# A change to a kernel

A Trainium2 kernel in raw Bass. Each change is traced through the code before it is run; then its result is given, and at the end why.

## The inputs

From the reference program:

~~~python
D_MODEL = 1024
BATCH = 1
SEQ = 512
DEPTH = 1
CHUNK = 64
Q_BLOCK = 128
EPS = 1e-6
D_MIX = D_MODEL
M_HEADS = 4
M_WIDTH = D_MIX // 2
M_HEAD_DIM = M_WIDTH // M_HEADS
CONV_WIDTH = 4
A_HEADS = 4
A_WIDTH = D_MIX - M_WIDTH
A_HEAD_DIM = A_WIDTH // A_HEADS
A_QK_DIM = A_HEAD_DIM // 2
IN_SIZES = (2 * M_WIDTH, M_WIDTH, M_WIDTH, M_HEADS, M_HEADS, A_WIDTH, A_WIDTH, A_WIDTH)
IN_COLS = sum(IN_SIZES)
IN_SPLITS = tuple(int(s) for s in np.cumsum(IN_SIZES)[:-1])
N_GROUPS = 4
EXPERTS_PER_GROUP = 8
N_EXPERTS = N_GROUPS * EXPERTS_PER_GROUP
TOP_K = 2
D_EXPERT = D_MODEL // 2
MOE_BLOCK = 256
PLE_DIM = 256
MIX_WIDTH = D_MODEL
POOL_WIDTH = MIX_WIDTH // 2
POOL_WINDOWS = (2, 4, 8, 16)
N_POOL_GROUPS = len(POOL_WINDOWS)
POOL_GROUP = POOL_WIDTH // N_POOL_GROUPS
HEAD_DIM = 64
ATTN_WIDTH = MIX_WIDTH - POOL_WIDTH
N_Q_HEADS = ATTN_WIDTH // HEAD_DIM
N_KV_HEADS = 2
GQA_GROUP = N_Q_HEADS // N_KV_HEADS
KV_WIDTH = N_KV_HEADS * HEAD_DIM
WINDOW = 128
BLOCK = 128
def setup_inputs(seed=0):
    out = dict(first_inputs(seed))
    for name, value in second_inputs(seed + 1).items():
        if name != "x":
            out[name + "_2"] = value
    return out
def setup_inputs(seed=0):
    import zlib
    import numpy as np
    out = dict(_drawn_inputs(seed))
    spreads = {}
    factors = {'norm1_w': 2.843,
     'b_igate': 64.0,
     'conv_b': 4.494,
     'm_norm_w': 3.349,
     'q_norm_w': 5.755,
     'k_norm_w': 4.75,
     'lambda_q1': 5.272,
     'a_norm_w': 3.881,
     'norm2_w': 3.847,
     'b_group': 6.177,
     'b_expert': 4.472,
     'attn_sinks_2': 200.0,
     'ln1_b_2': 2.889,
     'ln2_b_2': 3.154,
     'b_ple_gate_2': 8.0}
    for name, (base, spread) in spreads.items():
        noise = np.random.default_rng([zlib.crc32(name.encode()), seed]).standard_normal(out[name].shape)
        drawn = base * np.exp(spread * noise) if base else spread * noise
        out[name] = __import__('jax').numpy.asarray(drawn.astype(out[name].dtype))
    for name, factor in factors.items():
        out[name] = (out[name] * factor).astype(out[name].dtype)
    return out
~~~

## The kernel

This version passes the check below. Parts that the changes do not touch are left out, as marked.

~~~python
from contextlib import ExitStack
import numpy as np
import concourse.bass as bass
from concourse import mybir
F32 = mybir.dt.float32
BF16 = mybir.dt.bfloat16
F32R = mybir.dt.float32r
I32 = mybir.dt.int32
ALU = mybir.AluOpType
ACT = mybir.ActivationFunctionType
AX = mybir.AxisListType.X
P = 128
T = 512
D = 1024
TT = T // P
DT = D // P
RING = 6
UNIT = 4096
NEG = -1e30
EPS = 1e-6
LN_EPS = 1e-5
HEADS = 4
HD = 128
QK = 64
LAMBDA_INIT = 0.8 - 0.6
NE = 32
NG = 4
EG = NE // NG
FT = 4
BLK = 64
PER_EXPERT_MAX = -(-T // BLK)
BLOCKS_MAX = 2 * T // BLK + NE
BLOCKS_HELD = BLOCKS_MAX + PER_EXPERT_MAX + 2
NO_ROW = 2 * T
W2_HEADS = 8
PAIRS = W2_HEADS // 2
WINDOW = 128
POOL_STEP = 3
FFT = 4 * D // P
POOL_WINDOWS = (2, 4, 8, 16)
ALPHA = 2.0 ** 0.25
C_MQ, C_MK, C_MV, C_MO, C_GATES, C_AQ, C_AK, C_AV = 0, 512, 1024, 1536, 2048, 2056, 2568, 3080
R_N1, R_N2, R_CB, R_CW, R_MN, R_AN, R_PS, R_QN, R_KN = 0, 8, 16, 24, 56, 57, 58, 62, 63
N_PARAMS = 64
N_CONSTS2 = 24
N_SMALL = 17
N_CONSTS = 15
UNITS_1 = ["mq", "mk", "mo", "aq", "ak", "av", "mv", "out0", "out1"]
FF_UNITS = [f"{u}{4 * h + n}" for h in range(2) for u in ("up", "down") for n in range(4)]
SPLIT_2 = FF_UNITS + ["gate0", "gate1"]
UNITS_2 = ["q2", "kv2", "pool2", "mix0", "mix1"] + FF_UNITS + ["gate0", "gate1", "ple"]
DMAS_OF = {"q2": 8, "mix0": 3, "mix1": 3}
SECOND = len(UNITS_1) + 3 * NE
RAW_SLOTS = (2, 3, 4)
HI_SLOTS = (0, 1)
X_SLOT = 5
SPLIT_1 = UNITS_1[:7]
ROOTS = ([("n1", t) for t in range(TT)] + [("aq", t) for t in range(TT)]
         + [("ak", t) for t in range(TT)]
         + [(k, t) for t in range(TT) for k in ("fd", "fm")] + [("n2", t) for t in range(TT)]
         + [("l1", t) for t in range(TT)] + [("l2", t) for t in range(TT)])
ITEMS = [(i, h, kind) for i in range(TT) for h in range(HEADS) for kind in "dm"]
FIN_STEP = 13
BANKS = {"d": (2, 3, 6, 7), "m": (4, 5, 1, 0)}
def build(nc, A, out):
    ctx = ExitStack()
    def sb(name, shape, dt=F32):
        return ctx.enter_context(nc.sbuf_tensor(name, shape, dt))
    def sem(name):
        return ctx.enter_context(nc.semaphore(name))
    with ctx:
        base = -(-nc.sbuf_base // 32) * 32
        ring = sb("ring", [P, RING, UNIT])
        X = sb("X", [P, TT, D])
        HT = sb("HT", [P, DT, T])
        M = sb("M", [P, 17920])
        def as_r(name, a, *shape):
            return nc.alloc_sbuf_tensor_at(name, [P] + list(shape), F32R, offset=base + 4 * a)
        HT_AT = RING * UNIT + TT * D
        M_AT = HT_AT + DT * T
        ring_r = [as_r(f"ring_r{s}", s * UNIT, UNIT) for s in range(RING)]
        ident = sb("ident", [P, P])
        identb = sb("identb", [P, P], BF16)
# ... lines 84 to 105 left out
        def m(a, *shape):
            v = M[:, a:a + int(np.prod(shape))]
            if len(shape) == 2:
                v = v.rearrange("p (a b) -> p a b", a=shape[0])
            if len(shape) == 3:
                v = v.rearrange("p (a b c) -> p a b c", a=shape[0], b=shape[1])
            return v
        MV, MO = m(0, TT, 512), m(2048, TT, 512)
        QA, KA, AV = m(4096, HEADS, T), m(6144, HEADS, T), m(8192, TT, 512)
        MIXA = m(10240, HEADS, T)
        JUNK3 = m(15872, 2, D)
        JUNK2 = m(0, 2, D)
        PROWS = m(12288, P)[0:N_PARAMS]
        EE = m(12288, 2, 512)
        AD, ATD = m(13312, 512), m(13824, 512)
        DD, AM, ATM = m(14336, 512), m(14848, 512), m(15360, 512)
        ND, SQD, NM, SQM = m(15872, 512), m(16384, 512), m(16896, 512), m(17408, 512)
        RI, RF, RT, RB, RR, RM, REM = (m(14336 + 512 * k, T)[0:HEADS] for k in range(7))
        GTOK = m(13312, TT, 8)
        LAMIN = m(13376, 4, QK)[0:1]
        LAMP = m(13632, 2 * QK)[0:1]
        IOS, ROWV = m(10112, BLK).bitcast(I32), m(10176, 2 * TT)
        POS1H, BLK1H, BLKV = m(10240, 2 * TT, BLK), m(10752, 2 * TT, BLOCKS_HELD), m(11264, 2 * TT, BLOCKS_HELD)
        ROWF, HALF2 = m(15360, BLOCKS_HELD)[0:BLK], m(15424, BLOCKS_HELD)[0:BLK]
        QKM = X[:, :, :].rearrange("p t d -> p (t d)").rearrange("p (c t) -> p c t", c=8)
        HN = m(4096, TT, D)
        WR = m(8192, DT, NG + NE)
        BR = m(8480, NG + NE)
        SQS = (SQD, SQM)
        UPPER, ONESB = m(8576, P // 2).bitcast(BF16), m(8640, P // 2).bitcast(BF16)
        LG = m(8704, TT, NG + NE)
# ... lines 137 to 139 left out
        OHS = m(9440, TT * NE // 2).bitcast(BF16).rearrange("p (t e) -> p t e", t=TT)
        NB, BEF = m(9568, NE), m(9600, NE)
        TH = m(9632, NE * (PER_EXPERT_MAX - 1))
        IOG, IO8 = m(9856, TT * NG), m(9872, TT * EG)
        IOG4, IO88 = m(9856, TT, NG), m(9872, TT, EG)
        RS = m(9904, 8, TT)
        P2, DM = m(9936, TT), m(9940, TT)
        RANK = m(9952, TT + 1, NE)
        XG, GAIN2 = m(0, D)[0:BLK], m(1024, D)
        XTS = as_r("XTS", M_AT + 1536, DT, 2, BLK)
        YB = m(2560, 2, 512)[0:BLK]
        SG, HIDG = m(3584, FT, BLK), m(3840, FT, BLK)
        ids = m(15232, 2 * BLOCKS_HELD)[0:BLK].bitcast(I32).rearrange("p (n o) -> p n o", o=2)
        SUM2 = m(14592, 2 * BLK)
        HIDS = as_r("HIDS", M_AT + 14720, 2, FT, BLK)
        GUS = m(15872, 2, 512)
        HI = [as_r(f"hi{u}", a, UNIT) for u, a in enumerate((HT_AT, M_AT + UNIT, M_AT + 2 * UNIT))]
        YG = m(4096, 2, TT, D)
        BM = m(12288, W2_HEADS, 2 * P)
        DISTI = m(14336, 2 * P)
        Q2, K2, V2, U2, DP = m(0, PAIRS, T), m(2048, T), m(2560, TT, P), m(3072, 4, T), m(5120, 4, T)
        MIX2 = m(7168, DT, T)
        PW = m(11264, 2, T)
        SC2 = m(14336, 3, 2 * 2 * P).rearrange("p n (a k) -> p n a k", a=2)
        PT2 = m(15872, 2, 512)
        ATS = [as_r(f"ats{k}", M_AT + 8192 * k, FFT // 2, T) for k in range(2)]
        SQR = m(16384, 2, T)
        split_hi = [ring_r[k] for k in HI_SLOTS]
        HTS = [v[:, :].rearrange("p (k t) -> p k t", k=DT) for v in (ring_r[X_SLOT], HI[0])]
# ... lines 169 to 171 left out
        PIN = HT[:, 6:8, :].rearrange("p a b -> p (a b)").rearrange("p (t c) -> p t c", t=TT)
        PET = m(16384, 2, T)
        H5 = m(12288, DT, T)
        H5S = [as_r(f"h5s{k}", M_AT + a, DT, T) for k, a in enumerate((0, 12288))]
        GT = m(4096, 2, 512)
        OUT2 = m(8192, TT, D)
        ps = ctx.enter_context(nc.psum_tensor("ps", [P, 8, 512], F32))
        h_rows = nc.dram_tensor("h_rows", [T, D], F32, kind="Internal").ap()
        results = nc.dram_tensor("results", [NO_ROW, D], F32, kind="Internal").ap()
# ... lines 181 to 211 left out
        oh_ready = sem("oh_ready")
        tab_ready = sem("tab_ready")
        slots_hot = sem("slots_hot")
        idx_kept = [sem(f"idx_kept{k}") for k in range(2)]
        waits_met = sem("waits_met")
        ids_ready = sem("ids_ready")
        rows_in = sem("rows_in")
        xt_full = sem("xt_full")
        xt_hi = sem("xt_hi")
        xt_lo = sem("xt_lo")
        w_hi = sem("w_hi")
        w_lo = sem("w_lo")
        gate_raw_used = sem("gate_raw_used")
        up_raw_used = sem("up_raw_used")
# ... lines 226 to 228 left out
        gu_out = sem("gu_out")
        sum_full = sem("sum_full")
        sg_ready = sem("sg_ready")
        hid_gated = sem("hid_gated")
        hid_hi = sem("hid_hi")
        hid_ready = sem("hid_ready")
        y_full = sem("y_full")
# ... lines 236 to 265 left out
        last_turn = {}
        def open_turn(pe, key, bank):
            turn[key] = (bank, turns_of[bank])
            if turns_of[bank]:
                pe.wait_ge(empty[bank], turns_of[bank])
            turns_of[bank] += 1
            return ps[:, bank, :]
        def fill_turn(ins, key):
            ins.then_inc(full[turn[key][0]], 1)
        def filled(eng, key):
            eng.wait_ge(full[turn[key][0]], turn[key][1] + 1)
            return ps[:, turn[key][0], :]
        def leave(ins, key):
            ins.then_inc(empty[turn[key][0]], 1)
        def left(eng, key):
            eng.wait_ge(empty[turn[key][0]], turn[key][1] + 1)
# ... lines 282 to 301 left out
        def unit(pe, u):
            pe.wait_ge(slot_in[place[u][0]], place[u][1])
            return ring[:, place[u][0], :]
        def raw_loads(e, odd, s):
            return (e - odd) * 8 + (expert_base[s] + 16)
        def expert_slots(odd):
            return [(len(UNITS_1) + 3 * odd + k) % RING for k in range(3)]
        def each_expert(eng, work):
            def one(e, odd, ahead):
                before = eng.value_load(tab[0:1, 0, bass.ds(e, 1)], min_val=0, max_val=BLOCKS_MAX)
                extra = eng.value_load(tab[0:1, 1, bass.ds(e, 1)], min_val=0, max_val=PER_EXPERT_MAX - 1)
                with eng.If(extra > 0):
                    with eng.Fori(0, extra) as j:
                        work(e, before + j, odd, False, False)
                work(e, before + extra, odd, True, ahead)
            with eng.Fori(0, NE // 2 - 1) as ii:
                for odd in range(2):
                    one(2 * ii + odd, odd, True)
            one(NE - 2, 0, True)
            one(NE - 1, 1, False)
        def root(name, t):
            return ROOTS.index((name, t))
        def used_up(eng, u):
            if u in last_turn:
                filled(eng, last_turn[u])
            else:
                eng.wait_ge(unit_used, units_counted.index(u) + 1)
        units_counted = [u for u in FF_UNITS if u[:-1] == "down" and u not in ("down3", "down7")]
        def until(eng, s, value):
            eng.wait_ge(s, value)
            eng.sem_inc(waits_met, 1)
        block = ctx.enter_context(nc.Block())
        @block.tensor
        def _(pe):
            def transposes(key, bank, src, n, width=P, idn=None):
                o = open_turn(pe, key, bank)
                idn = ident[:, :] if idn is None else idn
                for c in range(n):
                    ins = pe.transpose(o[:, c * width:(c + 1) * width], src[:, c * P:(c + 1) * P], idn)
                fill_turn(ins, key)
# ... lines 342 to 408 left out
            def scores(n):
                i, h, kind = ITEMS[n]
                W = (i + 1) * P
# ... lines 412 to 434 left out
            def turned(n):
                i, h, kind = ITEMS[n]
                if kind == "d":
                    pe.wait_ge(ad_ready, n // 2 + 1)
                else:
                    left(pe, ("S", n, 1))
                transposes(("AT", n), BANKS[kind][2], AD if kind == "d" else AM, i + 1)
# ... lines 442 to 456 left out
            def final(i):
                left(pe, ("O", i, "d"))
                pe.wait_ge(fin_ready, i + 1)
                for kind in "dm":
                    transposes(("F", i, kind), BANKS[kind][2], ND if kind == "d" else NM, HEADS)
# ... lines 462 to 490 left out
            E = NG + NE
# ... lines 492 to 510 left out
            def turn_rows(g):
                until(pe, rows_in, g * 16 + 16)
                for k in range(DT):
                    ins = pe.transpose(ps[:, 6, k * BLK:(k + 1) * BLK], XG[:, k * P:(k + 1) * P], ident[0:BLK, 0:BLK])
                ins.then_inc(xt_full, 1)
            def expert_block(e, g, odd, last, ahead):
                raw = expert_slots(odd)
                def product(u, part):
                    until(pe, w_lo if part else w_hi, e * 6 + (2 * u + 2))
                    w = (ring_r[raw[u]] if part else HI[u])[:, :].rearrange("p (k c) -> p k c", k=DT)
                    for k in range(DT):
                        ins = pe.matmul(ps[:, u, :], XTS[:, k, :, :].rearrange("p s b -> p (s b)"), w[:, k, :],
                                        start=(part == 1 and k == 0), stop=(part == 0 and k == DT - 1))
                    return ins
                def summed(u):
                    until(pe, gu_out, g * 2 + (u + 1))
                    for f in range(FT):
                        ins = pe.matmul(ps[:, 2 + u, f * BLK:(f + 1) * BLK], GUS[:, u, f * P:(f + 1) * P],
                                        SUM2[:, 0:BLK], start=True, stop=True)
                    ins.then_inc(sum_full, 1)
                until(pe, xt_lo, g + 1)
                product(0, 1).then_inc(gate_raw_used, 1)
                product(0, 0).then_inc(gate_full, 1)
                product(1, 1).then_inc(up_raw_used, 1)
                product(1, 0).then_inc(up_full, 1)
                summed(0)
                summed(1)
                turn_rows(g + 1)
                until(pe, y_left, g * 2 + 1)
                until(pe, w_lo, e * 6 + 6)
                until(pe, hid_hi, g + 1)
                w_rest = ring_r[raw[2]][:, :].rearrange("p (k c) -> p k c", k=FT)
                w_top = HI[2][:, :].rearrange("p (k c) -> p k c", k=FT)
                for c in range(2):
                    for f in range(FT):
                        ins = pe.matmul(ps[0:BLK, 4 + c, :], HIDS[:, 0, f, :], w_rest[:, f, c * 512:(c + 1) * 512],
                                        start=(f == 0), stop=False)
                ins.then_inc(down_raw_used, 1)
                until(pe, hid_ready, g + 1)
                for c in range(2):
                    for a in range(2):
                        for f in range(FT):
                            ins = pe.matmul(ps[0:BLK, 4 + c, :], HIDS[:, a, f, :], w_top[:, f, c * 512:(c + 1) * 512],
                                            start=False, stop=(a == 1 and f == FT - 1))
                    ins.then_inc(y_full, 1)
            pe.wait_ge(tab_ready, 1)
# ... lines 557 to 585 left out
            def pooled(n):
                for q in range(POOL_STEP * n, min(POOL_STEP * (n + 1), 4 * DT)):
                    c, k = divmod(q, DT)
                    if q == 0:
                        unit(pe, "pool2")
                    w = ring[:, place["pool2"][0], :].rearrange("p (k c) -> p k c", k=DT)
                    if k == 0:
                        open_turn(pe, ("u2", c), c % 2)
                    ins = pe.matmul(ps[:, c % 2, :], w[:, k, c * P:(c + 1) * P], HT[:, k, :],
                                    start=(k == 0), stop=(k == DT - 1))
                    if k == DT - 1:
                        fill_turn(ins, ("u2", c))
            last_turn["pool2"] = ("u2", 3)
            def scores2(n):
                i, j = divmod(n, PAIRS)
                lo = P if i == 0 else 0
                for a in range(2):
                    r = slice(a * QK, (a + 1) * QK)
                    o = open_turn(pe, ("S2", n, a), 2 + 2 * (n % 2) + a)
                    fill_turn(pe.matmul(o[:, lo:2 * P], Q2[r, j, i * P:(i + 1) * P],
                                        K2[r, (i - 1) * P + lo:(i + 1) * P], start=True, stop=True),
                              ("S2", n, a))
            def turned2(n):
                i, j = divmod(n, PAIRS)
                pe.wait_ge(pr2_ready, 2 * n + 2)
                o = open_turn(pe, ("PT", n), 6)
                for a in range(2):
                    for b in range(1 if i == 0 else 0, 2):
                        ins = pe.transpose(o[:, (2 * a + b) * P:(2 * a + b + 1) * P],
                                           SC2[:, n % 3, a, b * P:(b + 1) * P], ident[:, :])
                fill_turn(ins, ("PT", n))
# ... lines 617 to 669 left out
            for j, u in enumerate(FF_UNITS):
# ... lines 671 to 692 left out
                if n % 4 == 0:
                    for t in range(TT):
                        for c in range(2):
                            open_turn(pe, ("dn", half_, t, c), 2 * t + c)
                    pe.wait_ge(at_ready, 16 * half_ + 16)
                pe.wait_ge(ff_w_hi, j + 1)
                pe.wait_ge(ff_w_lo, j + 1)
                def products(t, c):
                    for i, (a, b) in enumerate(((0, 0), (1, 0), (0, 1))):
                        for k in range(4):
                            ins = pe.matmul(ps[:, 2 * t + c, :], ATS[a][:, 4 * (n % 4) + k, t * P:(t + 1) * P],
                                            w[b][:, k, c * 512:(c + 1) * 512], start=(n % 4 == 0 and i == 0 and k == 0),
                                            stop=(n % 4 == 3 and i == 2 and k == 3))
                    return ins
# ... lines 707 to 749 left out
                def put(d, src):
                    sp.dma_start(d, src).then_inc(slot_in[s], 16)
                def columns(w, a, n):
                    return w[:, a:a + n].rearrange("(k p) c -> p k c", p=P)
# ... lines 754 to 782 left out
            def load_expert(e, odd):
                for s, w, k in zip(expert_slots(odd), ("w_gate", "w_up", "w_down"), (DT, DT, FT)):
                    src = A[w][0, bass.ds(e, 1)].rearrange("e (p k) c -> p (e k) c", p=P)
                    yield s, ring[:, s, :].rearrange("p (k c) -> p k c", k=k), src
            def small(dst, src, s=small_in):
                sp.dma_start(dst, src).then_inc(s, 16)
            def row(name, q):
                return A[name][0].rearrange("(q c) -> q c", q=q)
# ... lines 791 to 817 left out
            def freed(e, k):
                end = sp.value_load(tab[0:1, 0, bass.ds(e + 1, 1)], min_val=1, max_val=BLOCKS_MAX)
                sp.wait_ge((gate_raw_used, up_raw_used, down_raw_used)[k], end)
# ... lines 821 to 842 left out
        def _(pool):
            made = [0]
            def const(ins, wait=False):
                ins.then_inc(consts, 1)
                made[0] += 1
                if wait:
                    pool.wait_ge(consts, made[0])
            def select(t, pattern, base, mult, op, fill, wait=False):
                const(pool.affine_select(out=t, in_=t, pattern=pattern, base=base, channel_multiplier=mult,
                                         compare_op=op, fill=fill), wait)
# ... lines 853 to 869 left out
            def roots(names, width):
                for nm in names:
                    r = root(*nm)
                    pool.wait_ge(ms_ready, r + 1)
                    pool.tensor_tensor(rsv[:, r, 0:width], msv[:, r, 0:width], half[:, 0:width],
                                       ALU.pow).then_inc(root_done, 1)
# ... lines 876 to 914 left out
            def pick(k, g):
                pool.tensor_copy(idx[:, k, :], ids[:, bass.ds(g, 1), k]).then_inc(idx_kept[k], 1)
            def gather_rows():
                pool.indirect_dma_start(
                    out=XG, out_offset=None, in_=h_rows,
                    in_offset=bass.IndirectOffsetOnAxis(idx[:, 0, 0:1], 0),
                    bounds_check=T - 1, oob_is_err=False).then_inc(rows_in, 16)
            def scatter_results():
                pool.indirect_dma_start(
                    out=results, out_offset=bass.IndirectOffsetOnAxis(idx[:, 1, 0:1], 0),
                    in_=YB.rearrange("p c n -> p (c n)"), in_offset=None,
                    bounds_check=NO_ROW - 1, oob_is_err=False).then_inc(y_out, 16)
            def move_rows(e, g, odd, last, ahead):
                until(pool, y_left, g * 2 + 1)
                scatter_results()
                until(pool, xt_full, g + 2)
                pick(0, g + 2)
                until(pool, idx_kept[0], g + 3)
                gather_rows()
                until(pool, y_out, g * 16 + 16)
                pick(1, g)
                until(pool, idx_kept[1], g + 1)
            pool.wait_ge(idx_kept[0], 1)
            gather_rows()
            pool.wait_ge(ids_ready, 1)
            pool.wait_ge(xt_full, 1)
            pick(0, 1)
            pool.wait_ge(idx_kept[0], 2)
            gather_rows()
            each_expert(pool, move_rows)
            blocks = pool.value_load(tab[0:1, 0, NE:NE + 1], min_val=0, max_val=BLOCKS_MAX)
            until(pool, y_left, blocks * 2 + 1)
            scatter_results()
            done = [0]
            def step(ins, wait=True):
                ins.then_inc(pool_step, 1)
                done[0] += 1
                if wait:
                    pool.wait_ge(pool_step, done[0])
            for g, w in enumerate(POOL_WINDOWS):
                left(pool, ("u2", g))
                src, k, sh = U2[:, g, :], 0, 1
                while sh < w:
                    dst = PW[:, k, :]
                    step(pool.tensor_copy(dst[:, 0:sh], src[:, 0:sh]), False)
                    step(pool.tensor_tensor(dst[:, sh:T], src[:, sh:T], src[:, 0:T - sh], ALU.add))
                    src, k, sh = dst, 1 - k, 2 * sh
                dst = PW[:, k, :]
                step(pool.tensor_tensor(dst[:, 0:w], src[:, 0:w], inv16[:, 0:w], ALU.mult), False)
                step(pool.tensor_scalar(dst[:, w:T], src[:, w:T], 1.0 / w, None, ALU.mult))
                pool.tensor_tensor(DP[:, g, :], dst, U2[:, g, :], ALU.subtract).then_inc(pool_ready, 1)
                pool.wait_ge(pool_ready, g + 1)
            roots([("l1", t) for t in range(TT)] + [("l2", t) for t in range(TT)], 1)
            for t in range(TT):
                for c in range(2):
                    left(pool, ("h5", t, c))
                    a = (slice(None), slice(4 * c, 4 * c + 4), slice(t * P, (t + 1) * P))
                    pool.tensor_tensor(H5S[1][a], H5[a], H5S[0][a].bitcast(F32), ALU.subtract).then_inc(h5_lo, 1)
        @block.scalar
        def _(act):
            xt = A["x"][0].rearrange("(t p) c -> p t c", p=P)
            def small(dst, src, s):
                act.dma_start(dst, src).then_inc(s, 16)
# ... lines 978 to 984 left out
            def unit_hi(units, j, before, s_hi):
                if before:
                    used_up(act, before)
                s, loads = place[units[j]]
                act.wait_ge(slot_in[s], loads)
                act.activation(split_hi[j % 2][:, :], ring[:, s, :], ACT.Copy).then_inc(s_hi, 1)
            def hi_1(j):
                unit_hi(SPLIT_1, j, SPLIT_1[j - 2] if j >= 2 else None, w1_hi)
            hi_1(0)
            for t in range(TT):
                if t < TT - 1:
                    act.wait_ge(gates_read, t + 1)
                else:
                    filled(act, "gates")
                act.activation(HTS[0][:, :, t * P:(t + 1) * P], HT[:, :, t * P:(t + 1) * P], ACT.Copy).then_inc(x1_hi, 1)
            hi_1(1)
            filled(act, "lam")
            leave(act.activation(lamc[:, 0:2], ps[:, 7, 0:2], ACT.Exp), "lam")
            def silu(c):
                left(act, ("mq", c) if c < 4 else ("mk", c - 4))
                act.activation(QKM[:, c, :], EE[:, c % 2, :], ACT.Silu).then_inc(silu_done, 1)
# ... lines 1006 to 1058 left out
            def finals(i):
                act.activation(SQD, filled(act, ("O", i, "d")), ACT.Square).then_inc(fin_sq, 1)
                act.wait_ge(fin_in, i + 1)
                act.activation(SQM, NM, ACT.Square).then_inc(fin_sq, 1)
            def final_out(i):
                for kind, dst, gain in (("d", MIXA, R_AN), ("m", HT, R_MN)):
                    key = ("F", i, kind)
                    q = filled(act, key).rearrange("p (h t) -> p h t", h=HEADS)
                    leave(act.activation(dst[:, 0:HEADS, i * P:(i + 1) * P], q, ACT.Copy, scale=prm[:, gain:gain + 1]), key)
            for n in range(len(ITEMS) + 1):
                if n < len(ITEMS):
                    exps(n)
                if n >= 2 and ITEMS[n - 2][2] == "d":
                    key, W = ("AT", n - 2), (ITEMS[n - 2][0] + 1) * P
                    leave(act.activation(ATD[:, 0:W], filled(act, key)[:, 0:W], ACT.Copy), key)
                if n >= 9 and (n - 9) % 8 == 0:
                    finals((n - 9) // 8)
                if n >= FIN_STEP and (n - FIN_STEP) % 8 == 0:
                    final_out((n - FIN_STEP) // 8)
            finals(TT - 1)
# ... lines 1079 to 1093 left out
                act.wait_ge(hn_ready, t + 1)
                act.dma_start(h_rows[t * P:(t + 1) * P, :], HN[:, t, :]).then_inc(h_out, 16)
            act.wait_ge(r_dve, 1)
            act.activation(EXPG, D4, ACT.Exp).then_inc(r_act, 1)
            act.wait_ge(r_dve, 2)
            act.activation(P2, DM, ACT.Exp).then_inc(r_act, 1)
            def weights_hi(e, u, half_, odd):
                s = expert_slots(odd)[u]
                if half_ == 0:
                    act.wait_ge(slot_in[s], raw_loads(e, odd, s))
                c = slice(half_ * UNIT // 2, (half_ + 1) * UNIT // 2)
                act.activation(HI[u][:, c], ring[:, s, c], ACT.Copy).then_inc(w_hi, 1)
            def rows_hi(g):
                act.wait_ge(xt_full, g + 1)
                act.activation(XTS[:, :, 0, :], ps[:, 6, :].rearrange("p (k b) -> p k b", k=DT), ACT.Copy).then_inc(xt_hi, 1)
            def block_act(e, g, odd, last, ahead):
                def gate_or_up(u):
                    act.wait_ge((gate_full, up_full)[u], g + 1)
                    act.activation(GUS[:, u, :].rearrange("r (f p) -> r f p", f=FT),
                                   ps[:, u, :].rearrange("r (p f) -> r f p", f=FT), ACT.Copy).then_inc(gu_out, 1)
                gate_or_up(0)
                if ahead:
                    weights_hi(e + 1, 0, 0, 1 - odd)
                gate_or_up(1)
                act.wait_ge(sum_full, g * 2 + 1)
                act.activation(SG, ps[:, 2, 0:FT * BLK].rearrange("p (f b) -> p f b", f=FT),
                               ACT.Silu).then_inc(sg_ready, 1)
                act.wait_ge(hid_gated, g + 1)
                act.activation(HIDS[:, 0, :, :], HIDG, ACT.Copy).then_inc(hid_hi, 1)
                rows_hi(g + 1)
                if ahead:
                    weights_hi(e + 1, 0, 1, 1 - odd)
                    weights_hi(e + 1, 1, 0, 1 - odd)
                    weights_hi(e + 1, 1, 1, 1 - odd)
                act.wait_ge(y_out, g * 16 + 16)
                for c in range(2):
                    act.wait_ge(y_full, g * 2 + (c + 1))
                    act.activation(YB[:, c, :], ps[0:BLK, 4 + c, :], ACT.Copy).then_inc(y_left, 1)
                if ahead:
                    for half_ in range(2):
                        weights_hi(e + 1, 2, half_, 1 - odd)
            filled(act, "route")
            act.wait_ge(h_out, 16 * TT)
            for u in range(3):
                if u == 2:
                    filled(act, "slots")
                for half_ in range(2):
                    weights_hi(0, u, half_, 0)
            act.wait_ge(tab_ready, 1)
            rows_hi(0)
            act.preload_act_table(ACT.Silu)
            each_expert(act, block_act)
            blocks = act.value_load(tab[0:1, 0, NE:NE + 1], min_val=0, max_val=BLOCKS_MAX)
            act.wait_ge(y_out, blocks * 16 + 16)
# ... lines 1148 to 1151 left out
            for t in range(TT):
                leave(act.activation(HT[:, 0:4, t * P:(t + 1) * P],
                                     filled(act, ("x3", t, 0)).rearrange("p (k t) -> p k t", k=4), ACT.Copy), ("x3", t, 0))
            act.dma_start(WP2, A["w_pool_2"][0].rearrange("g c d -> c g d")).then_inc(wp_in, 16)
            for n in range(PAIRS):
                leave(act.activation(Q2[:, n, :], filled(act, ("q2", n)), ACT.Copy), ("q2", n))
            leave(act.activation(K2, filled(act, "k2"), ACT.Copy), "k2")
            leave(act.activation(V2, filled(act, "v2").rearrange("p (t d) -> p t d", t=TT), ACT.Copy), "v2")
            def pt_out(n):
                lo = 1 if n < PAIRS else 0
                dst, src = (v.rearrange("p (a b q) -> p a b q", a=2, b=2)[:, :, lo:2, :]
                            for v in (PT2[:, n % 2, :], filled(act, ("PT", n))))
                leave(act.activation(dst, src, ACT.Copy), ("PT", n))
            for n in range(19):
                if n < 16:
# ... lines 1167 to 1175 left out
                for c in range(4):
                    if n == (DT * c + DT - 1) // POOL_STEP + 1:
                        leave(act.activation(U2[:, c, :], filled(act, ("u2", c)), ACT.Copy), ("u2", c))
                if n >= 6 and (n - 6) % 4 == 0:
                    i = (n - 6) // 4
# ... lines 1181 to 1186 left out
            def ff_unit_hi(j):
                unit_hi(SPLIT_2, j, FF_UNITS[j - 2] if j >= 2 else f"mix{j}", ff_w_hi)
            ff_unit_hi(0)
            for t in range(TT):
                for c in range(2):
                    act.activation(HTS[0][:, 4 * c:4 * c + 4, t * P:(t + 1) * P],
                                   filled(act, ("h1", t, c)).rearrange("p (k t) -> p k t", k=4), ACT.Copy).then_inc(h1_hi, 1)
            for j, u in enumerate(FF_UNITS):
                ff_unit_hi(j + 1)
                if u[:-1] == "up":
                    for f in range(4 * int(u[-1]), 4 * int(u[-1]) + 4):
# ... lines 1198 to 1200 left out
                        act.wait_ge(sqr_ready, f + 1)
                        act.activation(ATS[0][:, f % 16, :], SQR[:, f % 2, :], ACT.Copy).then_inc(at_hi, 1)
                if u == "up7":
                    for dst, nm in ((LNG2, "ln2_g_2"), (LNB2, "ln2_b_2"), (BG, "b_ple_gate_2")):
# ... lines 1205 to 1222 left out
        def _(vec):
            steps = [0]
            def step(ins):
                ins.then_inc(dve_step, 1)
                steps[0] += 1
                vec.wait_ge(dve_step, steps[0])
            def mean_square(r, src, n, width=1, eps=EPS):
                vec.tensor_scalar(msv[:, r, 0:width], src, 1.0 / n, eps, ALU.mult, ALU.add).then_inc(ms_ready, 1)
            def rooted(r):
                vec.wait_ge(root_done, r + 1)
                return rsv[:, r, :]
            vec.wait_ge(consts, N_CONSTS)
            step(vec.reciprocal(inv16[:, :], inv16[:, :]))
            def ms1(t):
                vec.wait_ge(sumsq, t + 1)
                mean_square(t, st[:, t:t + 1], D)
# ... lines 1239 to 1247 left out
            def gained(key, t, c, first):
                w = prm[:, first + 4 * c:first + 4 * c + 4].unsqueeze(2).to_broadcast([P, 4, P])
                leave(vec.tensor_tensor(HT[:, 4 * c:4 * c + 4, t * P:(t + 1) * P],
                                        filled(vec, key).rearrange("p (k t) -> p k t", k=4), w, ALU.mult), key)
# ... lines 1252 to 1258 left out
            def unit_lo(units, j, s_hi, s_lo):
                s = place[units[j]][0]
                vec.wait_ge(s_hi, j + 1)
                vec.tensor_tensor(ring_r[s][:, :], ring[:, s, :], split_hi[j % 2][:, :].bitcast(F32),
                                  ALU.subtract).then_inc(s_lo, 1)
            def lo_1(j):
                unit_lo(SPLIT_1, j, w1_hi, w1_lo)
# ... lines 1266 to 1275 left out
            def conv(c):
                key = ("mq", c) if c < 4 else ("mk", c - 4)
                p, e = filled(vec, key), EE[:, c % 2, :]
                if c >= 2:
                    vec.wait_ge(silu_done, c - 1)
                w = [prm[:, R_CW + 8 * j + c:R_CW + 8 * j + c + 1] for j in range(4)]
                step(vec.tensor_scalar(e, p, w[3], prm[:, R_CB + c:R_CB + c + 1], ALU.mult, ALU.add))
                for s in (1, 2, 3):
                    ins = vec.scalar_tensor_tensor(out=e[:, s:T], in0=p[:, 0:T - s], scalar=w[3 - s], in1=e[:, s:T],
                                                   op0=ALU.mult, op1=ALU.add)
                    step(ins) if s < 3 else leave(ins, key)
# ... lines 1287 to 1338 left out
            def maximum(n):
                i, h, _ = ITEMS[n]
                k, W = n // 2, (i + 1) * P
                b = 16 + 8 * (k % 2)
                if h == 0 and i:
                    filled(vec, ("S", n - 1, 0))
                    vec.tensor_scalar(wrow[:, 0:i * P], wrow[:, 0:i * P], rg[:, 7 + i:8 + i], None, ALU.add).then_inc(w_ready, 1)
                filled(vec, ("S", n, 0))
                filled(vec, ("S", n, 1))
                step(vec.tensor_reduce(st[:, b:b + 2], ps[:, 2:4, 0:W], AX, ALU.max))
                vec.tensor_scalar(st[:, b + 2:b + 4], st[:, b:b + 2], -QK ** -0.5, None, ALU.mult).then_inc(nmax_ready, 1)
            def decayed(n):
                i, h, _ = ITEMS[n]
                W = (i + 1) * P
                left(vec, ("S", n, 0))
                if n >= 2:
                    filled(vec, ("AT", n - 2))
                d = 64 + 4 * (i % 2) + h
                leave(vec.tensor_tensor_reduce(AM[:, 0:W], filled(vec, ("S", n, 1))[:, 0:W], DD[:, 0:W], HD ** -0.5, 0.0,
                                               ALU.mult, ALU.add, st[:, d:d + 1]), ("S", n, 1))
# ... lines 1359 to 1372 left out
            def at_out(n):
                key, W = ("AT", n), (ITEMS[n][0] + 1) * P
                leave(vec.tensor_copy(ATM[:, 0:W], filled(vec, key)[:, 0:W]), key)
            def heads_of(v):
                return v.rearrange("p (h d) -> p h d", h=HEADS)
# ... lines 1378 to 1418 left out
            def ms2(t):
                vec.wait_ge(sumsq, TT + 8 + t + 1)
                mean_square(root("n2", t), st[:, 4 + t:5 + t], D)
# ... lines 1422 to 1436 left out
            def over(v, *shape):
                return v.to_broadcast([P] + list(shape))
            E = NG + NE
# ... lines 1440 to 1446 left out
            def first_of(dst, hit, iota, n):
                step(vec.scalar_tensor_tensor(out=C8[:, :, 0:n], in0=hit, scalar=-100.0, in1=iota, op0=ALU.mult, op1=ALU.add))
                step(vec.tensor_reduce(RS[:, 1, :], C8[:, :, 0:n], AX, ALU.min))
                step(vec.tensor_tensor(dst, C8[:, :, 0:n], over(RS[:, 1, :].unsqueeze(2), TT, n), ALU.is_equal))
# ... lines 1451 to 1497 left out
            leave(vec.tensor_scalar(ROWF, filled(vec, "slots")[0:BLK, 0:BLOCKS_HELD], float(NO_ROW), None, ALU.add), "slots")
            left(vec, "slots")
            step(vec.tensor_scalar(HALF2, ROWF, float(T), -float(T), ALU.is_ge, ALU.mult))
            vec.tensor_tensor(idx[:, 0, :], ROWF[:, 0:1], HALF2[:, 0:1], ALU.add).then_inc(idx_kept[0], 1)
            step(vec.tensor_copy(ids[:, :, 1], ROWF))
            vec.tensor_tensor(ids[:, :, 0], ROWF, HALF2, ALU.add).then_inc(ids_ready, 1)
            def weights_lo(e, u, odd, half_):
                s = expert_slots(odd)[u]
                c = slice(half_ * UNIT // 2, (half_ + 1) * UNIT // 2)
                vec.wait_ge(w_hi, e * 6 + (2 * u + half_ + 1))
                vec.tensor_tensor(ring_r[s][:, c], ring[:, s, c], HI[u][:, c].bitcast(F32),
                                  ALU.subtract).then_inc(w_lo, 1)
            def rows_lo(g):
                vec.wait_ge(xt_hi, g + 1)
                vec.tensor_tensor(XTS[:, :, 1, :], ps[:, 6, :].rearrange("p (k b) -> p k b", k=DT),
                                  XTS[:, :, 0, :].bitcast(F32), ALU.subtract).then_inc(xt_lo, 1)
            def block_vec(e, g, odd, last, ahead):
                if ahead:
                    weights_lo(e + 1, 0, 1 - odd, 0)
                vec.wait_ge(sg_ready, g + 1)
                vec.wait_ge(sum_full, g * 2 + 2)
                vec.tensor_tensor(HIDG, SG, ps[:, 3, 0:FT * BLK].rearrange("p (f b) -> p f b", f=FT),
                                  ALU.mult).then_inc(hid_gated, 1)
                vec.wait_ge(hid_hi, g + 1)
                vec.tensor_tensor(HIDS[:, 1, :, :], HIDG, HIDS[:, 0, :, :].bitcast(F32), ALU.subtract).then_inc(hid_ready, 1)
                rows_lo(g + 1)
                if ahead:
                    weights_lo(e + 1, 0, 1 - odd, 1)
                    for u in range(1, 3):
                        for half_ in range(2):
                            weights_lo(e + 1, u, 1 - odd, half_)
            for half_ in range(2):
                weights_lo(0, 0, 0, half_)
            rows_lo(0)
            for u in range(1, 3):
                for half_ in range(2):
                    weights_lo(0, u, 0, half_)
            each_expert(vec, block_vec)
            for t in range(TT):
                vec.wait_ge(yg_in[t], 32)
                step(vec.scalar_tensor_tensor(out=X[:, t, :], in0=YG[:, 0, t, :], scalar=wts[:, 0, t:t + 1], in1=X[:, t, :],
                                              op0=ALU.mult, op1=ALU.add))
                vec.scalar_tensor_tensor(out=X[:, t, :], in0=YG[:, 1, t, :], scalar=wts[:, 1, t:t + 1], in1=X[:, t, :],
# ... lines 1541 to 1562 left out
            def probabilities(n):
                lo, b = (P if n < PAIRS else 0), 32 + 8 * (n % 3)
                vec.wait_ge(exp2, 3 * n + 3)
                step(vec.tensor_tensor(st[:, b + 4:b + 6], st[:, b + 4:b + 6], st[:, b + 6:b + 8], ALU.add))
                step(vec.reciprocal(st[:, b + 4:b + 6], st[:, b + 4:b + 6]))
                for a in range(2):
                    vec.tensor_scalar(SC2[:, n % 3, a, lo:], SC2[:, n % 3, a, lo:], st[:, b + 4 + a:b + 5 + a], None,
                                      ALU.mult).then_inc(pr2_ready, 1)
# ... lines 1571 to 1575 left out
            def residual(c, t, key, scale=ALPHA):
                s = slice(c * 512, (c + 1) * 512)
                leave(vec.scalar_tensor_tensor(out=X[:, t, s], in0=X[:, t, s], scalar=scale, in1=filled(vec, key),
                                               op0=ALU.mult, op1=ALU.add), key)
            def ln_stats(name, t, key):
                b = 48 + 2 * t
                for c in range(2):
                    left(vec, ("o2", c, t) if key == "o2" else ("dn", 1, t, c))
                for c in range(2):
                    step(vec.bn_stats(bn[:, c, :], X[:, t, c * 512:(c + 1) * 512]))
                step(vec.bn_aggr(st[:, b:b + 2], bn[:, :, :].rearrange("p a b -> p (a b)")))
                mean_square(root(name, t), st[:, b + 1:b + 2], 1, 1, LN_EPS)
            def ln_apply(name, t, g, b_):
                b = 48 + 2 * t
                step(vec.tensor_scalar(X[:, t, :], X[:, t, :], st[:, b:b + 1], rooted(root(name, t))[:, 0:1],
                                       ALU.subtract, ALU.mult))
                step(vec.tensor_tensor(X[:, t, :], X[:, t, :], g, ALU.mult))
                vec.tensor_tensor(X[:, t, :], X[:, t, :], b_, ALU.add).then_inc(ln_ready, 1)
            def ff_unit_lo(j):
                unit_lo(SPLIT_2, j, ff_w_hi, ff_w_lo)
# ... lines 1596 to 1633 left out
            def gate_in_(n):
                c, t = divmod(n, TT)
                if n >= 2:
                    vec.wait_ge(out_ready, n - 1)
                leave(vec.tensor_tensor(GT[:, n % 2, :], filled(vec, ("gt", n)), BG[:, c * 512:(c + 1) * 512], ALU.add), ("gt", n))
# ... lines 1639 to 1649 left out
_OUT = (1, T, D)
def kernel(**inputs):
# ... lines 1652 to 1655 left out
    for name, value in inputs.items():
        a = np.ascontiguousarray(value)
        arrays[f"in_{name}"] = a
        args[name] = nc.dram_tensor(f"in_{name}", a.shape, mybir.dt.from_np(a.dtype), kind="ExternalInput").ap()
    out = nc.dram_tensor("result", _OUT, F32, kind="ExternalOutput").ap()
# ... lines 1661 to 1664 left out
~~~

## The check

Each version is built for the chip and then run in the instruction-level simulator with its race detector on. The run must end, and the outputs must be finite and agree with the reference within bounds. A version can fail by a data race, a semaphore race, a deadlock, NaN or inf, wrong values, a read of memory that it has not written, or a refusal by the build. The simulator fills memory that was never written with NaN and refuses most reads of bytes that still belong to an earlier tile. The race detector takes semaphore waits and drains, with what follows from them, as order. Queue order serves between TensorE's matmuls and transposes, except in the row-tile case below; on another engine it does not order a compute instruction's write after an earlier compute instruction's read, whatever the distance. It also counts as data races, when nothing orders them, two engines on one PSUM bank and 32-partition quadrant, reads included; two matmuls from different row tiles of one tiling mode into one bank and quadrant; and two Pool instructions in which different Q7 cores both read or both write the same 16 partitions, the cores being counted from each operand's start partition. A wait on an engine's compute instruction covers its earlier compute instructions. Most reads of SBUF or PSUM bytes last written under another tensor's name are refused, padding included.

## Change 1, to the kernel above

~~~diff
--- before.py
+++ after.py
@@ -61,6 +61,8 @@
          + [("l1", t) for t in range(TT)] + [("l2", t) for t in range(TT)])
 ITEMS = [(i, h, kind) for i in range(TT) for h in range(HEADS) for kind in "dm"]
 FIN_STEP = 13
+PARTS = [(0, 0, UNIT // 2), (0, UNIT // 2, 3 * UNIT // 4), (0, 3 * UNIT // 4, UNIT),
+         (1, 0, UNIT // 2), (1, UNIT // 2, UNIT), (2, 0, UNIT // 2), (2, UNIT // 2, UNIT)]
 BANKS = {"d": (2, 3, 6, 7), "m": (4, 5, 1, 0)}
 def build(nc, A, out):
     ctx = ExitStack()
@@ -126,6 +128,7 @@
         LAMP = m(13632, 2 * QK)[0:1]
         IOS, ROWV = m(10112, BLK).bitcast(I32), m(10176, 2 * TT)
         POS1H, BLK1H, BLKV = m(10240, 2 * TT, BLK), m(10752, 2 * TT, BLOCKS_HELD), m(11264, 2 * TT, BLOCKS_HELD)
+        ASKED = m(15488, 1)[0:1]
         ROWF, HALF2 = m(15360, BLOCKS_HELD)[0:BLK], m(15424, BLOCKS_HELD)[0:BLK]
         QKM = X[:, :, :].rearrange("p t d -> p (t d)").rearrange("p (c t) -> p c t", c=8)
         HN = m(4096, TT, D)
@@ -215,6 +218,7 @@
         idx_kept = [sem(f"idx_kept{k}") for k in range(2)]
         waits_met = sem("waits_met")
         ids_ready = sem("ids_ready")
+        rows_asked = sem("rows_asked")
         rows_in = sem("rows_in")
         xt_full = sem("xt_full")
         xt_hi = sem("xt_hi")
@@ -516,7 +520,7 @@
             def expert_block(e, g, odd, last, ahead):
                 raw = expert_slots(odd)
                 def product(u, part):
-                    until(pe, w_lo if part else w_hi, e * 6 + (2 * u + 2))
+                    until(pe, w_lo if part else w_hi, e * 7 + (2 * u + 3))
                     w = (ring_r[raw[u]] if part else HI[u])[:, :].rearrange("p (k c) -> p k c", k=DT)
                     for k in range(DT):
                         ins = pe.matmul(ps[:, u, :], XTS[:, k, :, :].rearrange("p s b -> p (s b)"), w[:, k, :],
@@ -525,8 +529,11 @@
                 def summed(u):
                     until(pe, gu_out, g * 2 + (u + 1))
                     for f in range(FT):
-                        ins = pe.matmul(ps[:, 2 + u, f * BLK:(f + 1) * BLK], GUS[:, u, f * P:(f + 1) * P],
+                        bank = 7 if u == 1 and f >= 2 else 2 + u
+                        ins = pe.matmul(ps[:, bank, f * BLK:(f + 1) * BLK], GUS[:, u, f * P:(f + 1) * P],
                                         SUM2[:, 0:BLK], start=True, stop=True)
+                        if u == 1 and f == 1:
+                            ins.then_inc(sum_full, 1)
                     ins.then_inc(sum_full, 1)
                 until(pe, xt_lo, g + 1)
                 product(0, 1).then_inc(gate_raw_used, 1)
@@ -537,14 +544,15 @@
                 summed(1)
                 turn_rows(g + 1)
                 until(pe, y_left, g * 2 + 1)
-                until(pe, w_lo, e * 6 + 6)
-                until(pe, hid_hi, g + 1)
+                until(pe, w_lo, e * 7 + 7)
                 w_rest = ring_r[raw[2]][:, :].rearrange("p (k c) -> p k c", k=FT)
                 w_top = HI[2][:, :].rearrange("p (k c) -> p k c", k=FT)
-                for c in range(2):
-                    for f in range(FT):
-                        ins = pe.matmul(ps[0:BLK, 4 + c, :], HIDS[:, 0, f, :], w_rest[:, f, c * 512:(c + 1) * 512],
-                                        start=(f == 0), stop=False)
+                for pair in range(2):
+                    until(pe, hid_hi, g * 2 + (pair + 1))
+                    for c in range(2):
+                        for f in (2 * pair, 2 * pair + 1):
+                            ins = pe.matmul(ps[0:BLK, 4 + c, :], HIDS[:, 0, f, :], w_rest[:, f, c * 512:(c + 1) * 512],
+                                            start=(f == 0), stop=False)
                 ins.then_inc(down_raw_used, 1)
                 until(pe, hid_ready, g + 1)
                 for c in range(2):
@@ -936,6 +944,7 @@
                 until(pool, idx_kept[1], g + 1)
             pool.wait_ge(idx_kept[0], 1)
             gather_rows()
+            pool.memset(ASKED, 0.0).then_inc(rows_asked, 1)
             pool.wait_ge(ids_ready, 1)
             pool.wait_ge(xt_full, 1)
             pick(0, 1)
@@ -1097,11 +1106,11 @@
             act.activation(EXPG, D4, ACT.Exp).then_inc(r_act, 1)
             act.wait_ge(r_dve, 2)
             act.activation(P2, DM, ACT.Exp).then_inc(r_act, 1)
-            def weights_hi(e, u, half_, odd):
-                s = expert_slots(odd)[u]
-                if half_ == 0:
+            def weights_hi(e, part, odd):
+                u, a, b = PARTS[part]
+                s, c = expert_slots(odd)[u], slice(a, b)
+                if a == 0:
                     act.wait_ge(slot_in[s], raw_loads(e, odd, s))
-                c = slice(half_ * UNIT // 2, (half_ + 1) * UNIT // 2)
                 act.activation(HI[u][:, c], ring[:, s, c], ACT.Copy).then_inc(w_hi, 1)
             def rows_hi(g):
                 act.wait_ge(xt_full, g + 1)
@@ -1113,32 +1122,34 @@
                                    ps[:, u, :].rearrange("r (p f) -> r f p", f=FT), ACT.Copy).then_inc(gu_out, 1)
                 gate_or_up(0)
                 if ahead:
-                    weights_hi(e + 1, 0, 0, 1 - odd)
+                    weights_hi(e + 1, 0, 1 - odd)
                 gate_or_up(1)
-                act.wait_ge(sum_full, g * 2 + 1)
+                act.wait_ge(sum_full, g * 3 + 1)
                 act.activation(SG, ps[:, 2, 0:FT * BLK].rearrange("p (f b) -> p f b", f=FT),
                                ACT.Silu).then_inc(sg_ready, 1)
-                act.wait_ge(hid_gated, g + 1)
-                act.activation(HIDS[:, 0, :, :], HIDG, ACT.Copy).then_inc(hid_hi, 1)
+                if ahead:
+                    weights_hi(e + 1, 1, 1 - odd)
+                for pair in range(2):
+                    act.wait_ge(hid_gated, g * 2 + (pair + 1))
+                    f = slice(2 * pair, 2 * pair + 2)
+                    act.activation(HIDS[:, 0, f, :], HIDG[:, f, :], ACT.Copy).then_inc(hid_hi, 1)
                 rows_hi(g + 1)
                 if ahead:
-                    weights_hi(e + 1, 0, 1, 1 - odd)
-                    weights_hi(e + 1, 1, 0, 1 - odd)
-                    weights_hi(e + 1, 1, 1, 1 - odd)
+                    for part in range(2, 5):
+                        weights_hi(e + 1, part, 1 - odd)
                 act.wait_ge(y_out, g * 16 + 16)
                 for c in range(2):
                     act.wait_ge(y_full, g * 2 + (c + 1))
                     act.activation(YB[:, c, :], ps[0:BLK, 4 + c, :], ACT.Copy).then_inc(y_left, 1)
                 if ahead:
-                    for half_ in range(2):
-                        weights_hi(e + 1, 2, half_, 1 - odd)
+                    for part in range(5, 7):
+                        weights_hi(e + 1, part, 1 - odd)
             filled(act, "route")
             act.wait_ge(h_out, 16 * TT)
-            for u in range(3):
-                if u == 2:
+            for part in range(7):
+                if part == 5:
                     filled(act, "slots")
-                for half_ in range(2):
-                    weights_hi(0, u, half_, 0)
+                weights_hi(0, part, 0)
             act.wait_ge(tab_ready, 1)
             rows_hi(0)
             act.preload_act_table(ACT.Silu)
@@ -1501,10 +1512,10 @@
             vec.tensor_tensor(idx[:, 0, :], ROWF[:, 0:1], HALF2[:, 0:1], ALU.add).then_inc(idx_kept[0], 1)
             step(vec.tensor_copy(ids[:, :, 1], ROWF))
             vec.tensor_tensor(ids[:, :, 0], ROWF, HALF2, ALU.add).then_inc(ids_ready, 1)
-            def weights_lo(e, u, odd, half_):
-                s = expert_slots(odd)[u]
-                c = slice(half_ * UNIT // 2, (half_ + 1) * UNIT // 2)
-                vec.wait_ge(w_hi, e * 6 + (2 * u + half_ + 1))
+            def weights_lo(e, part, odd):
+                u, a, b = PARTS[part]
+                s, c = expert_slots(odd)[u], slice(a, b)
+                vec.wait_ge(w_hi, e * 7 + (part + 1))
                 vec.tensor_tensor(ring_r[s][:, c], ring[:, s, c], HI[u][:, c].bitcast(F32),
                                   ALU.subtract).then_inc(w_lo, 1)
             def rows_lo(g):
@@ -1513,25 +1524,26 @@
                                   XTS[:, :, 0, :].bitcast(F32), ALU.subtract).then_inc(xt_lo, 1)
             def block_vec(e, g, odd, last, ahead):
                 if ahead:
-                    weights_lo(e + 1, 0, 1 - odd, 0)
+                    weights_lo(e + 1, 0, 1 - odd)
                 vec.wait_ge(sg_ready, g + 1)
-                vec.wait_ge(sum_full, g * 2 + 2)
-                vec.tensor_tensor(HIDG, SG, ps[:, 3, 0:FT * BLK].rearrange("p (f b) -> p f b", f=FT),
-                                  ALU.mult).then_inc(hid_gated, 1)
-                vec.wait_ge(hid_hi, g + 1)
+                for pair in range(2):
+                    vec.wait_ge(sum_full, g * 3 + (pair + 2))
+                    f = slice(2 * pair, 2 * pair + 2)
+                    vec.tensor_tensor(HIDG[:, f, :], SG[:, f, :],
+                                      ps[:, (3, 7)[pair], 0:FT * BLK].rearrange("p (f b) -> p f b", f=FT)[:, f, :],
+                                      ALU.mult).then_inc(hid_gated, 1)
+                vec.wait_ge(hid_hi, g * 2 + 2)
                 vec.tensor_tensor(HIDS[:, 1, :, :], HIDG, HIDS[:, 0, :, :].bitcast(F32), ALU.subtract).then_inc(hid_ready, 1)
                 rows_lo(g + 1)
                 if ahead:
-                    weights_lo(e + 1, 0, 1 - odd, 1)
-                    for u in range(1, 3):
-                        for half_ in range(2):
-                            weights_lo(e + 1, u, 1 - odd, half_)
-            for half_ in range(2):
-                weights_lo(0, 0, 0, half_)
+                    for part in range(1, 7):
+                        weights_lo(e + 1, part, 1 - odd)
+            vec.wait_ge(rows_asked, 1)
+            for part in range(3):
+                weights_lo(0, part, 0)
             rows_lo(0)
-            for u in range(1, 3):
-                for half_ in range(2):
-                    weights_lo(0, u, 0, half_)
+            for part in range(3, 7):
+                weights_lo(0, part, 0)
             each_expert(vec, block_vec)
             for t in range(TT):
                 vec.wait_ge(yg_in[t], 32)
~~~

### Trace

1. Hunks in order.
   - `PARTS`: seven column ranges. Unit 0 gets 0–2048, 2048–3072, 3072–4096; units 1 and 2 get halves.
   - `ASKED = m(15488, 1)[0:1]`: one float on partition 0 of M. New semaphore `rows_asked`.
   - `product`: the threshold becomes `e * 7 + (2 * u + 3)`.
   - `summed(1)`: f = 2, 3 go to bank 7, and `sum_full` rises three times per block.
   - Down product: the `hid_hi` wait is split by pair, the loops are reordered, and the `w_lo` target is `e * 7 + 7`.
   - Pool: `memset(ASKED)` after the first gather.
   - ACT: `weights_hi` takes a part; part 1 moves ahead of the `HIDS` copy, which becomes two copies.
   - ACT start-up: parts 0–6, with `slots` awaited at part 5.
   - DVE: `weights_lo` by part, `HIDG` in two multiplies, and a `rows_asked` wait before part 0.

2. Weight counts. ACT raises `w_hi` in the order 0..6 at start-up. In an `ahead` block its order is part 0, part 1, `range(2, 5)`, `range(5, 7)`, again 0..6. DVE runs `weights_lo` parts 0–2 and 3–6 at start-up, then 0 and `range(1, 7)`, with `vec.wait_ge(w_hi, e * 7 + (part + 1))`. For e = 0, `product(0, ·)` needs 3 (parts 0–2, all of unit 0), `product(1, ·)` needs 5, and down needs 7. For e = 1 these are 10, 12 and 14; for e = 31 they are 220, 222 and 224, and 7 × 32 = 224. The counts agree.

3. Does each unit still wait for its load? `if a == 0` is true for parts 0, 3 and 5, the first of each unit, and later parts follow in ACT's queue. No load wait was lost. At start-up, part 5 is the first to write `HI[2]` at M 8192–12288, where `BLKV` and `POS1H` lie, and `filled(act, "slots")` still stands before it.

4. Part 1 is now written right after Silu. Can it overwrite `HI[0]` columns 2048–3072 still in use? Readers are PE's `product(0, 0)` and DVE's `weights_lo(e, 1)`. In the same block `gate_or_up(0)` waits `gate_full` at g+1, which that product's last matmul raises. The PE had also waited `w_lo` at 7e+3, covering DVE's reads of unit 0. Parts 3 and 4 follow `up_full`; parts 5 and 6 follow both `y_full` waits, with `w_lo` at 7e+7 before them. All three units are protected.

5. In-place remainder: DVE writes `ring_r[s][:, c]` where ACT reads `ring[:, s, c]`. The `w_hi` wait for that exact part orders it, and PE reads of `ring_r` follow `w_lo` for the complete unit. Different parts do not overlap in columns, so reading part 2 as `ring` while part 1 carries the `ring_r` name touches no shared byte.

6. `sum_full`. For g = 0: 1 after `summed(0)`, 2 at u = 1, f = 1, 3 after f = 3. ACT waits 1; DVE waits 2 for pair 0 and 3 for pair 1. For g = 1: 4, 5, 6, against `g * 3 + 1` and `g * 3 + (pair + 2)`. At g = 47 the last value is 144. One engine raises it, so no substitute increment can meet a wait.

7. Bank contents. Pair 0 reads bank 3, f = 0, 1, columns 0–127. Pair 1 reads bank 7, f = 2, 3, columns 128–255, where `ps[:, bank, f * BLK:...]` put them. Each matmul is `start=True, stop=True`; per the Trainium skill's PSUM page such a start clears status bits, not data, so the earlier f survives. DVE on bank 3 can overlap PE on bank 7: different banks.

8. Is bank 7 free? In the printed loop, banks 0–6 serve products, sums, down and rows; 7 has no other user. Before block 0, the PE waits `xt_lo` at 1, raised by `rows_lo(0)`. That follows DVE's earlier reads, and through `xt_hi` ACT's earlier reads too. In block g+1 the PE has passed `hid_ready` of block g, which follows the pair 1 read. After the last block the same wait precedes any layer-two turn. Some turns on bank 7 are in left-out lines, but every pre-loop ACT or DVE read falls under this chain.

9. `HIDG`, `SG` and `HIDS`. DVE raises `hid_gated` to 2g+1 and 2g+2; ACT waits for each and copies exactly that pair. DVE waits `hid_hi` at 2g+2 before subtracting, so its own `HIDG` writes have completed through ACT's wait. `SG` is rewritten in g+1 after `sum_full` at 3g+4, which PE raises after `hid_ready`. DVE's next `HIDG` write follows `sg_ready` at g+2 by the same chain. ACT's next `HIDS` write follows block g's `y_full`. These buffers close.

10. Down accumulation. Pair 0 does c = 0 with f = 0, 1, then c = 1 with f = 0, 1; pair 1 adds f = 2, 3 to each. `start=(f == 0)` fires once in bank 4 and once in bank 5, so neither clears the other. `down_raw_used` rises once, on pair 1's final matmul, matching `freed`. PE reads `HIDS[:, 0, f, :]` only after the matching `hid_hi`.

11. Does the new order cycle? In an ahead block ACT raises part 0 before waiting on `sum_full`, so DVE's part 0 wait is met. Part 1 waits for nothing new. DVE then needs `sg_ready`, already issued, and PE sums that need only `gu_out`. PE's `turn_rows` needs Pool's gather, which precedes this block. `w_lo` at 7e+7 needs parts from the previous expert's last block, whose ACT waits were on an earlier `y_full`. No loop of waits appears.

12. `rows_asked`. Pool reaches the memset after `idx_kept[0]` ≥ 1, which DVE raises before its new wait. Pool's next waits, `ids_ready` and `xt_full`, come after the memset. Pool's left-out earlier lines precede the already required first gather, so nothing printed makes Pool depend on DVE's postponed work.

13. `ASKED` bytes. `BLOCKS_HELD` is 48 + 8 + 2 = 58: `ids` is 15232–15348, `ROWF` 15360–15418, `HALF2` 15424–15482. Column 15488 is outside all three, and outside `HIDS` (14720–15232) and `GUS` (from 15872). It lay in `ATM`; DVE wrote that and PE read it in the earlier attention. Routing results from PE reach DVE before `idx_kept[0]`, which orders the memset. `SC2` later covers it, but `rows_asked` orders the memset before DVE's whole loop, and the layer-two writers are downstream. Nobody reads the byte. An fp32 memset in SBUF on Pool is legal.

14. Operands: each `HIDG` multiply has one SBUF and one PSUM input, and slices match at [128, 2, 64]. The one added semaphore and M alias add no SBUF. The total semaphore count cannot be formed from the printed lines, but growth is one.

15. Nothing found is certain or even likely to fail. The riskiest new access is the early overwrite of `HI[0]` part 1, closed by `act.wait_ge((gate_full, up_full)[u], g + 1)` together with the product's `w_lo` wait. Second is bank 7, closed by `xt_lo` and `hid_ready`. The forecast is a pass, with residual doubt in left-out uses of bank 7 and M.

Verdict before the run: it passes the check (chance of passing: 89 in 100).

### Result

The version passed the check. It also gave the right result on a Trainium2 chip.

## Why change 1 passed

A near version failed with a data race:

~~~text
PsumBankConflict: PSUM bank conflict (core 0): DVE READ(ps) and the earlier PE WRITE(ps) both use PSUM bank 3, partitions 0-31, and nothing orders them: the earlier instruction is PE instruction #1288 and engine DVE is only synchronized with PE instructions through #1286.
Prior Instruction I-1886 :  PE Matmult out=[dt.float32@ps_set+1728:[[4096, 128], [1, 64]]] in=[dt.float32@M_set+14592:[[17920, 128], [1, 64]], dt.float32@M_set+16768:[[17920, 128], [1, 128]]] start_tensor_calc=True stop_tensor_calc=True tile_size=(128, 128) tile_position=(0, 0)  update:S[sum_full]++1
[cut]
~~~

From that version to this one:

~~~diff
--- before.py
+++ after.py
@@ -530,5 +530,6 @@
                     until(pe, gu_out, g * 2 + (u + 1))
                     for f in range(FT):
-                        ins = pe.matmul(ps[:, 2 + u, f * BLK:(f + 1) * BLK], GUS[:, u, f * P:(f + 1) * P],
+                        bank = 7 if u == 1 and f >= 2 else 2 + u
+                        ins = pe.matmul(ps[:, bank, f * BLK:(f + 1) * BLK], GUS[:, u, f * P:(f + 1) * P],
                                         SUM2[:, 0:BLK], start=True, stop=True)
                         if u == 1 and f == 1:
@@ -1530,5 +1531,5 @@
                     f = slice(2 * pair, 2 * pair + 2)
                     vec.tensor_tensor(HIDG[:, f, :], SG[:, f, :],
-                                      ps[:, 3, 0:FT * BLK].rearrange("p (f b) -> p f b", f=FT)[:, f, :],
+                                      ps[:, (3, 7)[pair], 0:FT * BLK].rearrange("p (f b) -> p f b", f=FT)[:, f, :],
                                       ALU.mult).then_inc(hid_gated, 1)
                 vec.wait_ge(hid_hi, g * 2 + 2)
~~~

The easiest place to break was the early start of the gated multiply. `summed(1)` now raises `sum_full` at `f == 1`, so DVE multiplies pair 0 while PE still issues f = 2 and f = 3. The line that keeps this right is `bank = 7 if u == 1 and f >= 2 else 2 + u`, with the matching read `ps[:, (3, 7)[pair], 0:FT * BLK]`.

The near version kept all four products in bank 3. Its message shows this: the PE output starts at 1728 = 3·512 + 192, which is f = 3, and its input at 16768 = 15872 + 512 + 384 is the same f. That is PE #1288. DVE was synchronized only through #1286, two instructions earlier, which fits f = 1, where the extra increment sits. The reader is then likely the pair 0 multiply; the message gives only `DVE READ(ps)`.

The columns are disjoint, but the rule goes by bank and 32-partition quadrant. It comes from the message and the check, and the Trainium skill's PSUM page says the same, with a hardware error and wrong data on the chip. The near version on a chip: not run. Reuse of bank 7 in the next block is held by `until(pe, hid_ready, g + 1)`.

The trace in hindsight. The forecast was right. Step 7 decided it: pair 0 in bank 3, pair 1 in bank 7, "DVE on bank 3 can overlap PE on bank 7: different banks". The near version's conflict is exactly the case without that split. Step 8 adds the reuse order through `hid_ready`.

Recounted: `w_hi` ends at 7·32 = 224; `sum_full` can reach at most 48·3 = 144, since `BLOCKS_MAX` = 48 bounds the number of blocks; column 15488 lies past `HALF2` (15424–15482) and before `GUS` (15872).

Step 8 (earlier uses of bank 7), step 12 (Pool's earlier lines) and step 13 (order before the memset) rested partly on left-out lines; the pass settles these doubts for the simulator, and the chip run gave the right result.

To carry over. When a semaphore increment is added midway through a group of matmuls so that another engine can read early, check that the later matmuls write a different PSUM bank (or quadrant) from the one being read; disjoint columns of one bank still conflict.
